# A change to a kernel

A Trainium2 kernel in raw Bass. Each change is traced through the code before it is run; then its result is given, and at the end why.

## The inputs

From the reference program:

~~~python
D_MODEL = 1024
BATCH = 1
SEQ = 256
DEPTH = 2
HEAD_DIM = D_MODEL // 8
DILATED_CONFIGS = ((128, 1), (512, 4), (2048, 16))
N_GROUPS = len(DILATED_CONFIGS)
N_SLOT_HEADS = 4
N_ATTN_HEADS = N_GROUPS * N_SLOT_HEADS
QKV_WIDTH = 3 * N_ATTN_HEADS * HEAD_DIM
ATTN_WIDTH = N_SLOT_HEADS * HEAD_DIM
N_MEM = 256
N_MEM_HEADS = 4
MEM_WIDTH = N_MEM_HEADS * HEAD_DIM
N_FOURIER_GROUPS = 4
FOURIER_GROUP_DIM = HEAD_DIM
FOURIER_WIDTH = N_FOURIER_GROUPS * FOURIER_GROUP_DIM
MIX_WIDTH = ATTN_WIDTH + MEM_WIDTH
D_FF = ((8 * D_MODEL // 3 + 255) // 256) * 256
N_EXPERTS = 8
TOP_K = 2
D_FF_EXPERT = 7 * D_MODEL // 2
ALPHA = (2.0 * DEPTH) ** 0.25
BETA = (8.0 * DEPTH) ** -0.25
LN_EPS = 1e-5
NEG_INF = -1e30
N_EVEN = (DEPTH + 1) // 2
N_ODD = DEPTH // 2
kernel_name = "hybrid_dilated_fourier_memory_moe_encoder"
~~~

The reference program's inputs, by name, type and shape:

~~~text
x: float32 [1, 256, 1024]
mem: float32 [1, 256, 1024]
a_w_in: float32 [1, 1024, 5120]
a_w_mem_kv: float32 [1, 1024, 1024]
a_w_out: float32 [1, 1024, 1024]
a_ln1_g: float32 [1, 1024]
a_ln1_b: float32 [1, 1024]
a_ffn_gate: float32 [1, 1024, 2816]
a_ffn_up: float32 [1, 1024, 2816]
a_ffn_down: float32 [1, 2816, 1024]
a_ln2_g: float32 [1, 1024]
a_ln2_b: float32 [1, 1024]
b_w_in: float32 [1, 1024, 1024]
b_fourier_g: float32 [1, 4, 128]
b_w_mem_kv: float32 [1, 1024, 1024]
b_w_out: float32 [1, 1024, 1024]
b_ln1_g: float32 [1, 1024]
b_ln1_b: float32 [1, 1024]
b_router_w: float32 [1, 1024, 8]
b_router_b: float32 [1, 8]
b_moe_gate: float32 [1, 8, 1024, 3584]
b_moe_up: float32 [1, 8, 1024, 3584]
b_moe_down: float32 [1, 8, 3584, 1024]
b_ln2_g: float32 [1, 1024]
b_ln2_b: float32 [1, 1024]
~~~

## The kernel

This version passes the check below. Parts that the changes do not touch are left out, as marked.

~~~python
import concourse.bass as bass
from concourse import mybir
from contextlib import ExitStack
def hybrid_encoder(nc, t):
    f32, f32r, i32 = mybir.dt.float32, mybir.dt.float32r, mybir.dt.int32
    ALU, ACT, AX = mybir.AluOpType, mybir.ActivationFunctionType, mybir.AxisListType
    P = 128
    _, S, D = t["x"].shape
    TT = S // P
    KC = D // P
    NM = t["mem"].shape[1]
    HD = D // 8
    NS = 4
    NG = 3
    AW = NS * HD
    FF = t["a_ffn_gate"].shape[2]
    NE, FE = t["b_moe_gate"].shape[1], t["b_moe_gate"].shape[3]
    PW = 512
    UNIT = 2048
    SCALE = float(HD) ** -0.5
# ... lines 21 to 23 left out
    NH = NG * NS
    assert (P, TT, KC, NM, AW) == (128, 2, 8, S, PW)
    PANEL = KC * PW // UNIT
    PROJ = t["a_w_in"].shape[2] // PW
    U_MEM_A = 0
    U_MEM_B = U_MEM_A + 2 * PANEL
    U_IN_A = U_MEM_B + 2 * PANEL
    U_OUT_A = U_IN_A + PROJ * PANEL
    U_FFN = U_OUT_A + 2 * PANEL
# ... lines 33 to 35 left out
    U_FFN_DOWN = U_FFN + FULL * 2 * PANEL + 2
    FCH = FF // P
    U_IN_B = U_FFN_DOWN + FCH // 2
    U_OUT_B = U_IN_B + 2 * PANEL
    U_MOE = U_OUT_B + 2 * PANEL
# ... lines 41 to 44 left out
    R = 6
    RD = 3
    CAP = P
    ctx = ExitStack()
    with ctx:
        base = (nc.sbuf_base + 31) // 32 * 32
        SLOT = UNIT * 4
        def at(name, shape, dt, off):
            return nc.alloc_sbuf_tensor_at(name, shape, dt, offset=base + off)
        RAW = at("RAW", [P, R, UNIT], f32, 0)
        HI = at("HI", [P, R, UNIT], f32r, R * SLOT)
        EXT = (R + RD) * SLOT
        EXT2 = EXT + RD * SLOT
        LOD = at("LOD", [P, RD, UNIT], f32r, EXT2)
        LOE = at("LOE", [P, RD, UNIT], f32r, EXT2 + RD * SLOT)
        REST0 = EXT2 + 2 * RD * SLOT
        EXTB = EXT2 + RD * SLOT
        QKT = at("QKT", [P, 2 * NH, S], f32, EXT)
# ... lines 63 to 79 stand in the diff
        MIXH = at("MIXH", [P, KC, S], f32r, REST0 + 8192)
        MIXL = at("MIXL", [P, KC, S], f32r, REST0 + 16384)
        M0 = REST0 + 24576
# ... lines 83 to 89 stand in the diff
        HB = at("HB", [P, TT, PW], f32, M0 + 12288)
        M1 = M0 + 16384
        QMT = at("QMT", [P, NS, S], f32, M1)
        KMT = [at("KMT0", [P, NS, S], f32, M1 + 4096), at("KMT1", [P, NS, S], f32, M1 + 8192)]
        VM = [at("VM0", [P, TT, PW], f32, M1 + 12288), at("VM1", [P, TT, PW], f32, M1 + 16384)]
        C0 = M1 + 20480
        IDN = at("IDN", [P, P], f32, C0)
        SM = at("SM", [P, 320], f32, C0 + 512)
        XG = at("XG", [P, TT, D], f32, REST0 + 8192)
        XEH = at("XEH", [P, KC, CAP], f32r, M0)
        XEL = at("XEL", [P, KC, CAP], f32r, M0 + 4096)
        ESIG = at("ESIG", [P, PW], f32, M0 + 8192)
        EH = at("EH", [P, PW], f32, M0 + 10240)
        EHTH = at("EHTH", [P, PW // P, CAP], f32r, M0 + 12288)
        EHTL = at("EHTL", [P, PW // P, CAP], f32r, M0 + 14336)
        YH = at("YH", [P, D], f32r, M1)
        YL = at("YL", [P, D], f32r, M1 + 4096)
        CURS = at("CURS", [P, TT, CAP], f32r, M1 + 8192)
# ... lines 108 to 111 left out
        RTL = at("RTL", [P, KC, S], f32r, M0 + 8192)
        RW = at("RW", [P, KC, NE], f32, M1)
        RWP = at("RWP", [P, KC, P], f32r, M1 + 4096)
        LT = at("LT", [2 * NE, S], f32, M1 + 8192)
# ... lines 116 to 125 left out
        CG = at("CG", [P, 1], f32, M1 + 12064)
        LNG4 = at("LNG4", [P, D], f32, M1 + 12288)
        LNB4 = at("LNB4", [P, D], f32, M1 + 16384)
        MX, NMX, SUM, RSUM = SM[:, 0:2], SM[:, 2:4], SM[:, 4:6], SM[:, 6:8]
        MXB, NMXB, SUMB, RSUMB = SM[:, 8:10], SM[:, 10:12], SM[:, 12:14], SM[:, 14:16]
# ... lines 131 to 133 left out
        FBN = SM[:, 72:120].rearrange("p (g s) -> p g s", g=8)
        FMV = SM[:, 120:136].rearrange("p (g s) -> p g s", g=8)
        FVE, FRS = SM[:, 136:144], SM[:, 144:152]
        PS = ctx.enter_context(nc.psum_tensor("PS", [P, 8, PW], f32))
# ... lines 138 to 142 left out
        used = sem("used")
        x_in, mem_in, idn_in, mask_in = sem("x_in"), sem("mem_in"), sem("idn_in"), sem("mask_in")
        ln_in, b_in, r_in, ln4_in, out_done = sem("ln_in"), sem("b_in"), sem("r_in"), sem("ln4_in"), sem("out_done")
        tp_done = sem("tp_done")
        th_done = sem("th_done")
        tp_free = sem("tp_free")
        pan_free = sem("pan_free")
        sc_done, sc_free, mx_done, ex_done = sem("sc_done"), sem("sc_free"), sem("mx_done"), sem("ex_done")
        pn_done, ptp_done, pt_done = sem("pn_done"), sem("ptp_done"), sem("pt_done")
        o_done, oh_done, ol_done = sem("o_done"), sem("oh_done"), sem("ol_done")
# ... lines 153 to 155 left out
        fa_done, fac_done = sem("fa_done"), sem("fac_done")
        xs_done, rw_done, lg_done = sem("xs_done"), sem("rw_done"), sem("lg_done")
# ... lines 158 to 165 left out
        fyh_done, fyl_done, fscat_done = sem("fyh_done"), sem("fyl_done"), sem("fscat_done")
        shift_done = sem("shift_done")
        v_chain = sem("v_chain")
        block = ctx.enter_context(nc.Block())
        def rows(w, k0, k1, c0, cn):
# ... lines 171 to 184 stand in the diff
            dense_units.append(rows(w[0], 0, KC, FULL * PW, REST))
        for n in range(FCH // 2):
# ... lines 187 to 194 stand in the diff
                w = t["b_moe_down"][0, e, bass.ds(p * PW + h * 2 * P, 2 * P), :]
                return w.rearrange("(c p) n -> p c n", p=P)
            w = t["b_moe_gate" if kind == "gate" else "b_moe_up"]
            return w[0, e, 4 * h * P:(4 * h + 4) * P, bass.ds(p * PW, PW)].rearrange("(c p) n -> p c n", p=P)
# ... lines 199 to 206 left out
        F_MEM, F_X = 0, 4
        F_K = 8
# ... lines 209 to 216 left out
        def fill_view(f, dst):
            c, w = dst.shape[1], dst.shape[2]
            return fbank(f)[:, 0:c * w].rearrange("p (c w) -> p c w", w=w)
        KPAN = {0: (0, KMT[0]), 2: (1, KMT[1])}
        for n in range(6):
# ... lines 222 to 240 stand in the diff
                sp.dma_start(RAW[:, u % R].rearrange("p (c n) -> p c n", c=c), src).then_inc(raw_in[u % R], 16)
            def load(ub, kind, e, p, h, o):
                sp.wait_ge(lo_done, ub + (o - R + 1))
                s, _turn = slot_of(o)
                c = 2 if kind == "down" else 4
                sp.dma_start(RAW[:, s].rearrange("p (c n) -> p c n", c=c),
                             expert_unit(kind, e, p, h)).then_inc(raw_in[s], 16)
# ... lines 248 to 261 left out
            sp.wait_ge(route_done, 1)
            n_pass = sp.value_load(NP_[0:1, 0:1], min_val=1, max_val=2)
            with sp.If(n_pass > 1):
                with sp.Fori(0, NE) as e:
# ... lines 266 to 277 stand in the diff
            for k, (g, b, s, n) in enumerate(norms):
                gp.wait_ge(s, n)
                gp.dma_start(LNG[:, :], t[g][0].partition_broadcast(P)).then_inc(ln_in, 16)
                gp.dma_start(LNB[:, :], t[b][0].partition_broadcast(P)).then_inc(ln_in, 16)
                if k == 1:
                    gp.wait_ge(x_done, 4)
                    gp.dma_start(DFTP[:, :, :], t["c_dftp"]).then_inc(b_in, 16)
                    gp.dma_start(DFTC[:, :, :], t["c_dftc"]).then_inc(b_in, 16)
# ... lines 286 to 295 left out
        def _(act):
            def hi(u):
                act.wait_ge(raw_in[u % R], 16 * (u // R + 1))
                if u >= RD:
                    act.wait_ge(used, u - RD + 1)
                nc.scalar.activation(HI[:, u % RD], RAW[:, u % R], ACT.Copy).then_inc(hi_done, 1)
            def hi_fill(f, dst):
                act.wait_ge(tp_done, f + 1)
                nc.scalar.activation(dst, fill_view(f, dst), ACT.Copy).then_inc(th_done, 1)
            def hi_fills(f0, dst):
                for j in range(2 * TT):
                    tt, k = divmod(j, 2)
                    hi_fill(f0 + j, dst[:, 4 * k:4 * k + 4, tt * P:(tt + 1) * P])
            def panel_out(n, dst, lo_bank):
                u = 2 * n if n < PAN_B else U_IN_B + 2 * (n - PAN_B)
                act.wait_ge(used, u + PANEL)
# ... lines 312 to 343 stand in the diff
            def hi_first(o):
                s, turn = slot_of(o)
                act.wait_ge(raw_in[s], turn * 16)
                nc.scalar.activation(HI[:, split_slot(o)], RAW[:, s], ACT.Copy).then_inc(hi_done, 1)
# ... lines 348 to 365 stand in the diff
            def sigmoids(p, w):
                act.wait_ge(used, U_FFN + 4 * p + (2 if p < FULL else 1))
                if p > 0:
                    act.wait_ge(h_done, p)
# ... lines 370 to 385 left out
            hi(U_FFN_DOWN + 2)
            hi(U_FFN_DOWN + 3)
            hidden_hi(FULL, 2)
            for u in range(U_FFN_DOWN + 4, U_IN_B + RD):
# ... lines 390 to 415 stand in the diff
            act.wait_ge(used, U_MOE)
            hi_first(RD)
            deviations(2)
            hi_first(RD + 1)
            hi_fills(F_X3, RTH)
            hi_first(RD + 2)
            act.wait_ge(x_done, 6)
            nc.scalar.activation(X[:, :, :], XG[:, :, :], ACT.Copy, scale=ALPHA).then_inc(xs_done, 1)
            act.wait_ge(le_done, 1)
            nc.scalar.activation(RS[:, 3], RS[:, 3], ACT.Exp).then_inc(ex8_done, 1)
# ... lines 426 to 435 left out
            def y_hi(done):
                for half in range(2):
                    nc.scalar.activation(YH[:, half * PW:(half + 1) * PW], PS[:, 2 + half], ACT.Copy,
                                         scale=CG[:, 0:1]).then_inc(done, 1)
# ... lines 440 to 494 left out
        def _(dve):
            chain = [0]
            def link(ins):
                mark(ins)
                settle()
            def mark(ins):
                chain[0] += 1
                ins.then_inc(v_chain, 1)
            def settle(n=None):
                dve.wait_ge(v_chain, chain[0] if n is None else n)
            def lo(u):
                dve.wait_ge(hi_done, u + 1)
                nc.vector.tensor_tensor(LOD[:, u % RD], RAW[:, u % R], HI[:, u % RD].bitcast(f32),
                                        ALU.subtract).then_inc(lo_done, 1)
            def lo_fills(f0, hi_t, lo_t, k0=0, c=4, n=2 * TT):
                for j in range(n):
                    tt, k = divmod(j, 2) if n == 2 * TT else (j, k0)
                    f = f0 + j
                    s0 = next(b for b in sorted(TH, reverse=True) if b <= f)
                    sl = (slice(None), slice(4 * k, 4 * k + c), slice(tt * P, (tt + 1) * P))
                    dve.wait_ge(th_done, TH[s0] + f - s0 + 1)
                    nc.vector.tensor_tensor(lo_t[sl], fill_view(f, lo_t[sl]), hi_t[sl].bitcast(f32),
                                            ALU.subtract).then_inc(tp_free, 1)
            def transposed_panel(f0, dst):
                for b in range(2):
# ... lines 520 to 579 stand in the diff
                dve.wait_ge(used, units)
                for tt in range(TT):
                    x = X[:, tt, half * PW:(half + 1) * PW]
                    mark(nc.vector.scalar_tensor_tensor(out=x, in0=x, scalar=ALPHA, in1=PS[:, half_bank(half, tt)],
                                                        op0=ALU.mult, op1=ALU.add))
                for tt in range(TT):
                    settle(chain[0] - TT + 1)
                    stats(tt, half)
            def norm(k, gain, bias, dst):
# ... lines 589 to 594 left out
                for tt in range(TT):
                    mark(nc.vector.scalar_tensor_tensor(out=X[:, tt, :], in0=X[:, tt, :], scalar=MV[:, tt, 0:1],
                                                        in1=gain[:, :], op0=ALU.subtract, op1=ALU.mult))
                    if tt == 0:
                        dve.wait_ge(sd_done, k + 1)
                        link(nc.vector.reciprocal(RSTD, RSTD))
                for tt in range(TT):
                    settle()
                    nc.vector.scalar_tensor_tensor(out=dst[:, tt, :], in0=X[:, tt, :], scalar=RSTD[:, tt:tt + 1],
                                                   in1=bias[:, :], op0=ALU.mult, op1=ALU.add).then_inc(x_done, 1)
# ... lines 605 to 624 stand in the diff
            lo_fills(F_X1, XTH, XTL)
            def gated(p, w):
                dve.wait_ge(sig_done, TT * (p + 1))
                nc.vector.tensor_tensor(SIG[:, :, 0:w], PS[:, 0:2, 0:w], SIG[:, :, 0:w], ALU.mult).then_inc(gs_done, 1)
            def hidden(p, w):
                dve.wait_ge(used, U_FFN + 4 * p + (4 if p < FULL else 2))
# ... lines 631 to 633 left out
                nc.vector.tensor_tensor(HB[:, :, 0:w], PS[:, 2:4, 0:w], SIG[:, :, 0:w], ALU.mult).then_inc(h_done, 1)
# ... lines 635 to 653 left out
            for u in range(U_FFN_DOWN + 4, U_IN_B + 2):
                lo(u)
            for half in range(2):
                residual(half, U_IN_B)
# ... lines 658 to 693 stand in the diff
            link(nc.vector.memset(POSC[:, :, 0, :], -1.0))
            nc.vector.memset(POSC[:, :, 1, :], 0.0).then_inc(acc_done, 4)
            dve.wait_ge(acc_done, 4)
            lo_first(RD)
            logit, rank, sel, ex, top = (RS[:, i] for i in (0, 1, 2, 3, 4))
            dve.wait_ge(lg_done, 1)
            nc.vector.tensor_copy(LT[:, :], PS[0:2 * NE, 0, 0:S]).then_inc(lt_done, 1)
# ... lines 701 to 843 left out
        def _(pe):
# ... lines 845 to 848 left out
            def fills(f0, src, n=2 * TT):
                for j in range(n):
                    tt, k = divmod(j, 2)
                    fill(f0 + j, [src[:, tt, (4 * k + i) * P:(4 * k + i + 1) * P] for i in range(4)])
# ... lines 853 to 861 left out
            def unit(u, xh, xl, k0, c, banks, first, last):
                w = UNIT // c
                n = w // len(banks)
                wh = HI[:, u % RD].rearrange("p (c n) -> p c n", c=c)
                wl = LOD[:, u % RD].rearrange("p (c n) -> p c n", c=c)
                pe.wait_ge(lo_done, u + 1)
                for i in range(c):
                    for half in range(len(banks)):
                        for tt in range(TT):
                            tok, col = slice(tt * P, (tt + 1) * P), slice(half * n, (half + 1) * n)
                            ins = three(PS[:, banks[half] + tt, 0:n], xh[:, k0 + i, tok], xl[:, k0 + i, tok],
                                        wh[:, i, col], wl[:, i, col], first and i == 0, last and i == c - 1)
                ins.then_inc(used, 1)
            def first_panel(u, f0, src, n_norm, bank, xh=XTH, xl=XTL):
# ... lines 876 to 882 left out
                for tt in range(TT):
                    pe.wait_ge(tp_free, f0 + 2 * tt + 2)
                    tok = slice(tt * P, (tt + 1) * P)
                    for c in range(KC):
                        h, i = divmod(c, 4)
                        wh = HI[:, (u + h) % RD].rearrange("p (c n) -> p c n", c=4)[:, i, :]
                        wl = LOD[:, (u + h) % RD].rearrange("p (c n) -> p c n", c=4)[:, i, :]
                        ins = three(PS[:, bank + tt], xh[:, c, tok], xl[:, c, tok], wh, wl, c == 0, c == KC - 1)
                        if tt == TT - 1 and i == 3:
                            ins.then_inc(used, 1)
# ... lines 893 to 951 stand in the diff
                    pe.wait_ge(pan_free, n - 1)
# ... lines 953 to 969 stand in the diff
                    fill(F_H + 2 * p + tt, [HB[:, tt, i * P:(i + 1) * P] for i in range(c)])
            for p in range(FULL):
                if p > 0:
                    pe.wait_ge(gs_done, p)
# ... lines 974 to 994 left out
            for g in range(NS):
                if g == 2:
                    pe.wait_ge(pan_free, PAN_B + 2)
                for tt in range(TT):
                    last = nc.tensor.matmul(PS[:, g], UF[:, tt, g * HD:(g + 1) * HD], DFTP[:, tt, :],
                                            start=(tt == 0), stop=(tt == TT - 1))
                last.then_inc(fa_done, 1)
# ... lines 1002 to 1020 stand in the diff
            for c in range(KC):
                nc.tensor.matmul(PS[:, 0, 0:S], RWP[:, c, :], RTH[:, c, :], start=(c == 0), stop=False)
                last = nc.tensor.matmul(PS[:, 0, 0:S], RWP[:, c, :], RTL[:, c, :], start=False, stop=(c == KC - 1))
            last.then_inc(lg_done, 1)
            pe.wait_ge(lt_done, 1)
            for tt in range(TT):
                last = nc.tensor.transpose(PS[:, 1, tt * 2 * NE:(tt + 1) * 2 * NE], LT[:, tt * P:(tt + 1) * P],
                                           IDN[0:2 * NE, 0:2 * NE])
            last.then_inc(ltt_done, 1)
# ... lines 1030 to 1039 left out
            def gather(cur):
                pe.wait_ge(cur_done, cur)
                for c in range(KC):
                    for tt in range(TT):
                        last = nc.tensor.matmul(PS[:, 5 + c // 4, (c % 4) * P:(c % 4 + 1) * P],
# ... lines 1045 to 1048 left out
            def scatter(done):
                for i in range(4):
                    tt, half = divmod(i, 2)
# ... lines 1052 to 1137 left out
            pe.wait_ge(fyl_done, 2)
            scatter(fscat_done)
def _constants(shapes):
    import numpy as np
    s, p = shapes["x"][1], 128
# ... lines 1143 to 1155 stand in the diff
    norm = 1.0 / np.sqrt(s * hd)
    dftc = np.stack([np.cos(cang) * norm, -np.sin(cang) * norm], 1).astype(np.float32)
    idx = np.arange(p)
    tri = (idx[:, None] < idx[None, :]).astype(np.float32)
    e = np.arange(8)
# ... lines 1161 to 1185 left out
~~~

## The check

Each version is built for the chip and then run in the instruction-level simulator with its race detector on. The run must end, and the outputs must be finite and agree with the reference within bounds. A version can fail by a data race, a semaphore race, a deadlock, NaN or inf, wrong values, a read of memory that it has not written, or a refusal by the build. The simulator fills memory that was never written with NaN and refuses most reads of bytes that still belong to an earlier tile.

## Change 1, to the kernel above

~~~diff
--- before.py
+++ after.py
@@ -63,17 +63,17 @@
         V = at("V", [P, TT, NG * AW], f32, EXTB)
         TAIL = EXTB + TT * NG * AW * 4
         STG = at("STG", [P, 2, TT, PW], f32, TAIL)
-        PT = at("PT", [P, NG * TT, S], f32, TAIL)
-        MASK = at("MASK", [P, TT, NG, S], f32, TAIL + 6144)
+        PT = at("PT", [P, 8, P], f32, TAIL)
+        MASK = at("MASK", [P, TT, PW], f32, TAIL + 8192)
         HTH = at("HTH", [P, FCH, S], f32r, EXT)
         HTL = at("HTL", [P, FCH, S], f32r, EXTB)
         UF = at("UF", [P, TT, PW], f32, EXT)
         DFTP = at("DFTP", [P, TT, 2 * S], f32, EXT + 4096)
         DFTC = at("DFTC", [P, 2, P], f32, EXT + 8192)
-        FA = at("FA", [P, 2, 2 * S], f32, EXT + 9216)
-        FG = at("FG", [P, AW], f32, EXT + 13312)
-        STGB = at("STGB", [P, TT, PW], f32, EXTB)
-        PTB = at("PTB", [P, TT, S], f32, EXTB + 4096)
+        FA = at("FA", [P, NS, 2 * S], f32, EXT + 9216)
+        FG = at("FG", [P, AW], f32, EXT + 17408)
+        STGB = at("STGB", [P, TT, PW], f32, EXTB + 2 * SLOT)
+        PTB = at("PTB", [P, 4, P], f32, EXTB + 2 * SLOT + 4096)
         X = at("X", [P, TT, D], f32, REST0)
         XTH = at("XTH", [P, KC, S], f32r, REST0 + 8192)
         XTL = at("XTL", [P, KC, S], f32r, REST0 + 16384)
@@ -83,7 +83,7 @@
         MEMX = at("MEMX", [P, TT, D], f32, RD * 0 + EXT)
         MTH = at("MTH", [P, KC, S], f32r, M0)
         MTL = at("MTL", [P, KC, S], f32r, M0 + 8192)
-        PR = at("PR", [P, 2, TT, NG * S], f32, M0)
+        PR = at("PR", [P, 2, TT, PW], f32, M0)
         LNG = at("LNG", [P, D], f32, M0)
         LNB = at("LNB", [P, D], f32, M0 + 4096)
         SIG = at("SIG", [P, TT, PW], f32, M0 + 8192)
@@ -171,14 +171,15 @@
             return w[k0 * P:k1 * P, bass.ds(c0, cn)].rearrange("(c p) n -> p c n", p=P)
         def panel_units(w, c0):
             return [rows(w, 4 * h, 4 * h + 4, c0, PW) for h in range(PANEL)]
+        def out_units(w):
+            return [rows(w, 4 * h, 4 * h + 4, n * PW, PW) for h in range(2) for n in range(2)]
         dense_units = []
         for w in (t["a_w_mem_kv"], t["b_w_mem_kv"]):
             for n in range(2):
                 dense_units += panel_units(w[0], n * PW)
         for n in range(PROJ):
             dense_units += panel_units(t["a_w_in"][0], n * PW)
-        for n in range(2):
-            dense_units += panel_units(t["a_w_out"][0], n * PW)
+        dense_units += out_units(t["a_w_out"][0])
         for n in range(FULL):
             dense_units += panel_units(t["a_ffn_gate"][0], n * PW) + panel_units(t["a_ffn_up"][0], n * PW)
         for w in (t["a_ffn_gate"], t["a_ffn_up"]):
@@ -187,8 +188,7 @@
             dense_units.append(rows(t["a_ffn_down"][0], 2 * n, 2 * n + 2, 0, D))
         for n in range(2):
             dense_units += panel_units(t["b_w_in"][0], n * PW)
-        for n in range(2):
-            dense_units += panel_units(t["b_w_out"][0], n * PW)
+        dense_units += out_units(t["b_w_out"][0])
         assert len(dense_units) == U_MOE
         def expert_unit(kind, e, p, h):
             if kind == "down":
@@ -222,19 +222,48 @@
             KPAN[4 + n] = (2 + n, QKT[:, NS * n:NS * n + NS])
         KPAN[13] = (8, QMT)
         PAN_OUT_A, PAN_B, PAN_OUT_B = 14, 14, 16
-        JOBS = [("slot", h, h, NG) for h in range(NS)] + [("mem0", h, NS + h, 1) for h in range(NS)]
-        JOBS += [("mem1", h, NS + h, 1) for h in range(NS)]
+        JOBS = [("slot", h, h) for h in range(NS)] + [("mem0", h, NS + h) for h in range(NS)]
+        JOBS += [("mem1", h, NS + h) for h in range(NS)]
+        JOBS_A, JOBS_B = range(0, 2 * NS), range(2 * NS, 3 * NS)
+        def width(j):
+            return PW if JOBS[j][0] == "slot" else S
+        def blocks(j):
+            out = [(tt, kt * P) for kt in range(TT) for tt in range(TT)]
+            if JOBS[j][0] == "slot":
+                out += [(tt, grp * P) for grp in (2, 3) for tt in range(TT)]
+            return out
+        def score_bank(j, tt):
+            if j in JOBS_A:
+                return PS[:, 2 * (j % 2) + tt, 0:width(j)]
+            return PS[:, 4 + j % 2, tt * S:(tt + 1) * S]
+        def scores_of(j):
+            if j in JOBS_A:
+                return PS[:, 2 * (j % 2):2 * (j % 2) + 2, 0:width(j)]
+            return PS[:, 4 + j % 2].rearrange("p (t s) -> p t s", t=TT)
+        def prob_blocks(j):
+            if j in JOBS_A:
+                return PS[:, 4:6].rearrange("p b n -> p (b n)")[:, 0:len(blocks(j)) * P]
+            return PS[:, 6]
+        def prob_sbuf(j):
+            return (PT if j in JOBS_A else PTB)[:, 0:len(blocks(j)), :].rearrange("p b n -> p (b n)")
         O_FOURIER = 2 * NS
         def o_index(j):
             return j if j < O_FOURIER else j + NS
+        def out_bank(i):
+            if i < O_FOURIER:
+                return PS[:, 6 + i % 2, 0:S]
+            if i < O_FOURIER + NS:
+                return PS[:, i - O_FOURIER, 0:S]
+            return PS[:, 7, (i % 2) * S:(i % 2 + 1) * S]
         def half_bank(half, tt):
             return half * 2 + tt
         @block.sync
         def _(sp):
             sp.dma_start(IDN[:, :], t["c_ident"]).then_inc(idn_in, 16)
-            sp.dma_start(MEMX[:, :, :], t["mem"][0].rearrange("(t p) d -> p t d", p=P)).then_inc(mem_in, 16)
-            sp.dma_start(X[:, :, :], t["x"][0].rearrange("(t p) d -> p t d", p=P)).then_inc(x_in, 16)
+            sp.dma_start(MEMX[:, :, :], t["mem"][0].rearrange("(p t) d -> p t d", t=TT)).then_inc(mem_in, 16)
             for u, src in enumerate(dense_units):
+                if u == 2:
+                    sp.dma_start(X[:, :, :], t["x"][0].rearrange("(p t) d -> p t d", t=TT)).then_inc(x_in, 16)
                 if u >= R:
                     sp.wait_ge(lo_done, u - R + 1)
                 c = src.shape[1]
@@ -266,12 +295,12 @@
                     expert(1, e)
             for tt in range(TT):
                 sp.wait_ge(x_done, 6 + tt + 1)
-                sp.dma_start(t["out"][0, tt * P:(tt + 1) * P, :], X[:, tt, :]).then_inc(out_done, 16)
+                sp.dma_start(t["out"][0].rearrange("(p t) d -> p t d", t=TT)[:, tt, :], X[:, tt, :]).then_inc(out_done, 16)
             sp.wait_ge(out_done, 16 * TT)
         @block.gpsimd
         def _(gp):
-            gp.wait_ge(tp_free, F_K + 2 * 8)
-            gp.dma_start(MASK[:, :, :, :], t["c_mask"]).then_inc(mask_in, 16)
+            gp.wait_ge(used, 4)
+            gp.dma_start(MASK[:, :, :], t["c_mask"]).then_inc(mask_in, 16)
             norms = [("a_ln1_g", "a_ln1_b", ol_done, 2 * NS),
                      ("a_ln2_g", "a_ln2_b", x_done, 2),
                      ("b_ln1_g", "b_ln1_b", ol_done, 4 * NS)]
@@ -312,32 +341,23 @@
                 if n in KPAN and KPAN[n][0] >= 2:
                     act.wait_ge(tp_done, F_K + 2 * (KPAN[n][0] - 1))
                 nc.scalar.activation(dst, PS[:, lo_bank:lo_bank + 2], ACT.Copy).then_inc(pan_free, 1)
-            def attention(jobs):
-                def exps(j):
-                    act.wait_ge(mx_done, j + 1)
-                    b, w = j % 2, JOBS[j][3] * S
-                    nmx, total = (NMX, SUM) if b == 0 else (NMXB, SUMB)
-                    for tt in range(TT):
-                        nc.scalar.activation(PR[:, b, tt, 0:w], PR[:, b, tt, 0:w], ACT.Exp, bias=nmx[:, tt:tt + 1],
-                                             scale=SCALE, accum_out=total[:, tt:tt + 1]).then_inc(ex_done, 1)
-                def probs_t(j):
-                    act.wait_ge(ptp_done, j + 1)
-                    if j > 0:
-                        act.wait_ge(o_done, o_index(j - 1) + 1)
-                    g = JOBS[j][3]
-                    dst = PTB if j >= O_FOURIER else PT
-                    nc.scalar.activation(dst[:, 0:g * TT, :].rearrange("p a s -> p (a s)"),
-                                         PS[:, 3:6].rearrange("p b n -> p (b n)")[:, 0:g * TT * S],
-                                         ACT.Copy).then_inc(pt_done, 1)
-                exps(jobs[0])
-                for j in jobs:
-                    probs_t(j)
-                    if j + 1 in jobs:
-                        exps(j + 1)
-                    mix_hi(o_index(j), JOBS[j][2])
+            def exps(j):
+                act.wait_ge(mx_done, j + 1)
+                b, w = j % 2, width(j)
+                nmx, total = (NMX, SUM) if b == 0 else (NMXB, SUMB)
+                for tt in range(TT):
+                    nc.scalar.activation(PR[:, b, tt, 0:w], PR[:, b, tt, 0:w], ACT.Exp, bias=nmx[:, tt:tt + 1],
+                                         scale=SCALE, accum_out=total[:, tt:tt + 1]).then_inc(ex_done, 1)
+            def probs_t(j):
+                act.wait_ge(ptp_done, j + 1)
+                if j > 0:
+                    act.wait_ge(o_done, o_index(j - 1) + 1)
+                nc.scalar.activation(prob_sbuf(j), prob_blocks(j), ACT.Copy).then_inc(pt_done, 1)
+            def job_hi(j):
+                mix_hi(o_index(j), JOBS[j][2])
             def mix_hi(i, chunk):
                 act.wait_ge(o_done, i + 1)
-                nc.scalar.activation(MIXH[:, chunk, :], PS[:, 6 + i % 2, 0:S], ACT.Copy).then_inc(oh_done, 1)
+                nc.scalar.activation(MIXH[:, chunk, :], out_bank(i), ACT.Copy).then_inc(oh_done, 1)
             def deviations(k):
                 act.wait_ge(var_done, k + 1)
                 nc.scalar.activation(RSTD, VE, ACT.Sqrt).then_inc(sd_done, 1)
@@ -348,18 +368,27 @@
             hi_fills(F_MEM, MTH)
             for u in range(RD):
                 hi(u)
-            hi_fills(F_X, XTH)
             for n in range(PAN_B):
                 hi(2 * n + 3)
                 hi(2 * n + 4)
+                if n == 0:
+                    hi_fills(F_X, XTH)
                 if n in KPAN:
                     panel_out(n, STG[:, KPAN[n][0] % 2], 2 * (n % 2))
                 elif n in (1, 3):
                     panel_out(n, VM[n // 2][:, :, :], 2 * (n % 2))
                 else:
                     panel_out(n, V[:, :, (n - 10) * PW:(n - 9) * PW], 2 * (n % 2))
-            attention(range(0, 2 * NS))
-            for u in range(U_OUT_A + RD, U_FFN + RD):
+            exps(0)
+            exps(1)
+            for j in JOBS_A:
+                probs_t(j)
+                job_hi(j)
+                if j + 2 in JOBS_A:
+                    exps(j + 2)
+                if j == JOBS_A[-2]:
+                    hi(U_OUT_A + RD)
+            for u in range(U_OUT_A + RD + 1, U_FFN + RD):
                 hi(u)
             deviations(0)
             hi_fills(F_X1, XTH)
@@ -390,26 +419,32 @@
                 hi(u)
             deviations(1)
             hi_fills(F_X2, XTH)
-            for u in (U_IN_B + 3, U_IN_B + 4):
-                hi(u)
+            hi(U_IN_B + 3)
             panel_out(PAN_B, UF[:, :, :], 0)
-            hi(U_IN_B + 5)
+            hi(U_IN_B + 4)
             act.wait_ge(fvar_done, 1)
             nc.scalar.activation(FRS, FVE, ACT.Sqrt).then_inc(fsd_done, 1)
+            hi(U_IN_B + 5)
             hi(U_IN_B + 6)
             panel_out(PAN_B + 1, STGB[:, :, :], 2)
             for g in range(NS):
                 act.wait_ge(fa_done, g + 1)
-                if g >= 2:
-                    act.wait_ge(o_done, O_FOURIER + g - 1)
-                nc.scalar.activation(FA[:, g % 2], PS[:, g], ACT.Copy).then_inc(fac_done, 1)
-                if g >= 1:
-                    mix_hi(O_FOURIER + g - 1, g - 1)
-            mix_hi(O_FOURIER + NS - 1, NS - 1)
-            attention(range(2 * NS, 3 * NS))
-            hi(U_MOE - 1)
-            for o in range(RD):
-                hi_first(o)
+                nc.scalar.activation(FA[:, g], PS[:, g], ACT.Copy).then_inc(fac_done, 1)
+            b0 = JOBS_B[0]
+            exps(b0)
+            for g in range(NS):
+                mix_hi(O_FOURIER + g, g)
+            exps(b0 + 1)
+            for j in JOBS_B:
+                probs_t(j)
+                job_hi(j)
+                if j + 2 in JOBS_B:
+                    exps(j + 2)
+                if j == b0:
+                    hi(U_MOE - 1)
+                elif j in (b0 + 1, b0 + 2):
+                    hi_first(j - b0 - 1)
+            hi_first(RD - 1)
             act.wait_ge(r_in, 80)
             act.wait_ge(rw_done, 1)
             nc.scalar.activation(RWP[:, :, 0:NE], RW[:, :, :], ACT.Copy).then_inc(rw_done, 1)
@@ -520,60 +555,43 @@
                     dve.wait_ge(tp_done, f0 + b + 1)
                     d = dst[:, 2 * b:2 * b + 2, :]
                     nc.vector.tensor_copy(d, fill_view(f0 + b, d)).then_inc(tp_free, 1)
-            def attention(jobs):
-                def scores(j):
-                    kind, h, _, g = JOBS[j]
-                    b = j % 2
-                    flat = PS[:, 0:3].rearrange("p b n -> p (b n)")
-                    dve.wait_ge(sc_done, j + 1)
-                    if j >= 2:
-                        dve.wait_ge(ptp_done, j - 1)
-                    if kind == "slot":
-                        if j == 0:
-                            dve.wait_ge(mask_in, 16)
-                        for i in range(NG):
-                            slope = 2.0 ** (-(i * NS + h + 1) * 8.0 / NH)
-                            ins = nc.vector.scalar_tensor_tensor(
-                                out=PR[:, b, :, i * S:(i + 1) * S], in0=MASK[:, :, i, :], scalar=slope / SCALE,
-                                in1=flat.rearrange("p (t g s) -> p t g s", t=TT, g=NG)[:, :, i, :],
-                                op0=ALU.mult, op1=ALU.add)
-                            link(ins) if i < NG - 1 else ins.then_inc(sc_free, 1)
-                    else:
-                        nc.vector.tensor_copy(PR[:, b, :, 0:S], flat[:, 0:TT * S].rearrange("p (t s) -> p t s", t=TT)
-                                              ).then_inc(sc_free, 1)
-                def maxima(j):
-                    b, w = j % 2, JOBS[j][3] * S
-                    mx, nmx = (MX, NMX) if b == 0 else (MXB, NMXB)
-                    dve.wait_ge(sc_free, j + 1)
-                    link(nc.vector.tensor_reduce(mx, PR[:, b, :, 0:w], AX.X, ALU.max))
-                    nc.vector.tensor_scalar(nmx, mx, -SCALE, None, ALU.mult).then_inc(mx_done, 1)
-                def normalise(j):
-                    b, w = j % 2, JOBS[j][3] * S
-                    total, r = (SUM, RSUM) if b == 0 else (SUMB, RSUMB)
-                    dve.wait_ge(ex_done, TT * (j + 1))
-                    link(nc.vector.reciprocal(r, total))
-                    for tt in range(TT):
-                        nc.vector.tensor_scalar(PR[:, b, tt, 0:w], PR[:, b, tt, 0:w], r[:, tt:tt + 1], None,
-                                                ALU.mult).then_inc(pn_done, 1)
-                scores(jobs[0])
-                maxima(jobs[0])
-                for j in jobs:
-                    if j + 1 in jobs:
-                        scores(j + 1)
-                    normalise(j)
-                    if j + 1 in jobs:
-                        maxima(j + 1)
-                    if j - 1 in jobs:
-                        mix_lo(o_index(j - 1), JOBS[j - 1][2])
-                mix_lo(o_index(jobs[-1]), JOBS[jobs[-1]][2])
+            def scores(j):
+                kind, h, _ = JOBS[j]
+                dst = PR[:, j % 2, :, 0:width(j)]
+                dve.wait_ge(sc_done, j + 1)
+                if j >= 2:
+                    dve.wait_ge(ptp_done, j - 1)
+                if kind == "slot":
+                    if j == 0:
+                        dve.wait_ge(mask_in, 16)
+                    nc.vector.scalar_tensor_tensor(out=dst, in0=MASK[:, :, :], in1=scores_of(j),
+                                                   scalar=2.0 ** (-(h + 1) * 8.0 / NH) / SCALE,
+                                                   op0=ALU.mult, op1=ALU.add).then_inc(sc_free, 1)
+                else:
+                    nc.vector.tensor_copy(dst, scores_of(j)).then_inc(sc_free, 1)
+            def maxima(j):
+                mx, nmx = (MX, NMX) if j % 2 == 0 else (MXB, NMXB)
+                dve.wait_ge(sc_free, j + 1)
+                link(nc.vector.tensor_reduce(mx, PR[:, j % 2, :, 0:width(j)], AX.X, ALU.max))
+                nc.vector.tensor_scalar(nmx, mx, -SCALE, None, ALU.mult).then_inc(mx_done, 1)
+            def normalise(j):
+                b, w = j % 2, width(j)
+                total, r = (SUM, RSUM) if b == 0 else (SUMB, RSUMB)
+                dve.wait_ge(ex_done, TT * (j + 1))
+                link(nc.vector.reciprocal(r, total))
+                for tt in range(TT):
+                    nc.vector.tensor_scalar(PR[:, b, tt, 0:w], PR[:, b, tt, 0:w], r[:, tt:tt + 1], None,
+                                            ALU.mult).then_inc(pn_done, 1)
+            def job_lo(j):
+                mix_lo(o_index(j), JOBS[j][2])
+            def mix_lo(i, chunk):
+                dve.wait_ge(oh_done, i + 1)
+                nc.vector.tensor_tensor(MIXL[:, chunk, :], out_bank(i), MIXH[:, chunk, :].bitcast(f32),
+                                        ALU.subtract).then_inc(ol_done, 1)
             def lo_first(o):
                 dve.wait_ge(hi_done, U_MOE + o + 1)
                 nc.vector.tensor_tensor(lo_slot(split_slot(o)), RAW[:, slot_of(o)[0]], HI[:, split_slot(o)].bitcast(f32),
                                         ALU.subtract).then_inc(lo_done, 1)
-            def mix_lo(i, chunk):
-                dve.wait_ge(oh_done, i + 1)
-                nc.vector.tensor_tensor(MIXL[:, chunk, :], PS[:, 6 + i % 2, 0:S], MIXH[:, chunk, :].bitcast(f32),
-                                        ALU.subtract).then_inc(ol_done, 1)
             def stats(tt, half):
                 mark(nc.vector.bn_stats(BN[:, tt, 6 * half:6 * half + 6], X[:, tt, half * PW:(half + 1) * PW]))
             def residual(half, units):
@@ -605,20 +623,30 @@
             lo_fills(F_MEM, MTH, MTL)
             for u in range(RD):
                 lo(u)
-            lo_fills(F_X, XTH, XTL)
             for n in range(PAN_B):
-                if n > 0 and n - 1 in KPAN:
-                    lo(2 * n + 3)
-                    lo(2 * n + 4)
+                lo(2 * n + 3)
+                lo(2 * n + 4)
+                if n == 0:
+                    lo_fills(F_X, XTH, XTL)
+                elif n - 1 in KPAN:
                     transposed_panel(F_K + 2 * KPAN[n - 1][0], KPAN[n - 1][1])
-                else:
-                    lo(2 * n + 3)
-                    lo(2 * n + 4)
+            scores(0)
+            maxima(0)
             transposed_panel(F_K + 2 * KPAN[PAN_B - 1][0], KPAN[PAN_B - 1][1])
-            attention(range(0, 2 * NS))
-            lo(U_OUT_A + 3)
+            scores(1)
+            normalise(0)
+            maxima(1)
+            for j in JOBS_A:
+                if j + 1 in JOBS_A:
+                    normalise(j + 1)
+                if j + 2 in JOBS_A:
+                    scores(j + 2)
+                    maxima(j + 2)
+                if j == JOBS_A[-1]:
+                    lo(U_OUT_A + RD)
+                job_lo(j)
             lo(U_OUT_A + 4)
-            residual(0, U_OUT_A + 2)
+            residual(0, U_OUT_A + 3)
             lo(U_OUT_A + 5)
             residual(1, U_OUT_A + 4)
             norm(0, LNG, LNB, X)
@@ -658,36 +686,53 @@
             norm(1, LNG, LNB, X)
             lo_fills(F_X2, XTH, XTL)
             lo(U_IN_B + 2)
+            nc.vector.memset(RWP[:, :, :].bitcast(f32), 0.0).then_inc(rw_done, 1)
             lo(U_IN_B + 3)
-            lo(U_IN_B + 4)
             uv = UF[:, :, :].rearrange("p t (g c) -> p (t g) c", c=HD)
             dve.wait_ge(pan_free, PAN_B + 1)
             for i in range(TT * NS):
-                link(nc.vector.bn_stats(FBN[:, i, :], uv[:, i, :]))
-                link(nc.vector.bn_aggr(FMV[:, i, :], FBN[:, i, :]))
+                mark(nc.vector.bn_stats(FBN[:, i, :], uv[:, i, :]))
+            settle()
+            for i in range(TT * NS):
+                mark(nc.vector.bn_aggr(FMV[:, i, :], FBN[:, i, :]))
+            settle()
             nc.vector.tensor_scalar(FVE, FMV[:, :, 1], EPS, None, ALU.add).then_inc(fvar_done, 1)
-            lo(U_IN_B + 5)
             dve.wait_ge(fsd_done, 1)
             link(nc.vector.reciprocal(FRS, FRS))
             for i in range(TT * NS):
-                link(nc.vector.tensor_scalar(uv[:, i, :], uv[:, i, :], FMV[:, i, 0:1], FRS[:, i:i + 1],
+                mark(nc.vector.tensor_scalar(uv[:, i, :], uv[:, i, :], FMV[:, i, 0:1], FRS[:, i:i + 1],
                                              ALU.subtract, ALU.mult))
             dve.wait_ge(b_in, 48)
+            settle()
             for tt in range(TT):
                 nc.vector.tensor_tensor(UF[:, tt, :], UF[:, tt, :], FG[:, :], ALU.mult).then_inc(un_done, 1)
-            lo(U_IN_B + 6)
+            for u in range(U_IN_B + 4, U_OUT_B + RD):
+                lo(u)
             transposed_panel(F_QB, QMT)
+            b0 = JOBS_B[0]
+            scores(b0)
+            maxima(b0)
+            scores(b0 + 1)
+            normalise(b0)
+            maxima(b0 + 1)
             for g in range(NS):
                 mix_lo(O_FOURIER + g, g)
-            attention(range(2 * NS, 3 * NS))
-            lo(U_MOE - 1)
-            residual(0, U_OUT_B + 2)
-            for o in range(RD):
-                lo_first(o)
-            nc.vector.memset(RWP[:, :, :].bitcast(f32), 0.0).then_inc(rw_done, 1)
+            for j in JOBS_B:
+                if j + 1 in JOBS_B:
+                    normalise(j + 1)
+                if j + 2 in JOBS_B:
+                    scores(j + 2)
+                    maxima(j + 2)
+                if j == b0 + 1:
+                    lo(U_MOE - 1)
+                elif j > b0 + 1:
+                    lo_first(j - b0 - 2)
+                job_lo(j)
+            lo_first(RD - 1)
             dve.wait_ge(rw_done, 2)
             nc.vector.tensor_tensor(RWP[:, :, NE:2 * NE], RW[:, :, :], RWP[:, :, 0:NE].bitcast(f32),
                                     ALU.subtract).then_inc(rw_done, 1)
+            residual(0, U_OUT_B + 3)
             residual(1, U_OUT_B + 4)
             norm(2, LNG, LNB, XG)
             lo_fills(F_X3, RTH, RTL)
@@ -893,59 +938,53 @@
             def panel(u, xh, xl, bank):
                 unit(u, xh, xl, 0, 4, (bank,), True, False)
                 unit(u + 1, xh, xl, 4, 4, (bank,), False, True)
-            def attention(jobs, vals):
-                flat = PS[:, 0:3].rearrange("p b n -> p (b n)")
-                flat_t = PS[:, 3:6].rearrange("p b n -> p (b n)")
-                def scores(j):
-                    kind, h, _, g = JOBS[j]
-                    if j > 0:
-                        pe.wait_ge(sc_free, j)
-                    for tt in range(TT):
-                        for i in range(g):
-                            if kind == "slot":
-                                q, k = QKT[:, i * NS + h, :], QKT[:, NH + i * NS + h, :]
-                            else:
-                                q, k = QMT[:, h, :], KMT[0 if kind == "mem0" else 1][:, h, :]
-                            o = (tt * g + i) * S
-                            last = nc.tensor.matmul(flat[:, o:o + S], q[:, tt * P:(tt + 1) * P], k, start=True, stop=True)
-                    last.then_inc(sc_done, 1)
-                def probs_t(j):
-                    g = JOBS[j][3]
-                    pe.wait_ge(pn_done, TT * (j + 1))
-                    if j > 0:
-                        pe.wait_ge(pt_done, j)
-                    for a in range(g * TT):
+            def scores(j):
+                kind, h, _ = JOBS[j]
+                if j >= 2:
+                    pe.wait_ge(sc_free, j - 1)
+                for tt in range(TT):
+                    out, tok = score_bank(j, tt), slice(tt * P, (tt + 1) * P)
+                    if kind == "slot":
+                        nc.tensor.matmul(out[:, 0:S], QKT[:, h, tok], QKT[:, NH + h, :], start=True, stop=True)
+                        for grp in (1, 2):
+                            last = nc.tensor.matmul(out[:, (grp + 1) * P:(grp + 2) * P], QKT[:, grp * NS + h, tok],
+                                                    QKT[:, NH + grp * NS + h, tok], start=True, stop=True)
+                    else:
+                        last = nc.tensor.matmul(out, QMT[:, h, tok], KMT[0 if kind == "mem0" else 1][:, h, :],
+                                                start=True, stop=True)
+                last.then_inc(sc_done, 1)
+            def probs_t(j):
+                pe.wait_ge(pn_done, TT * (j + 1))
+                if j > 0:
+                    pe.wait_ge(pt_done, j)
+                for b, (tt, col) in enumerate(blocks(j)):
+                    last = nc.tensor.transpose(prob_blocks(j)[:, b * P:(b + 1) * P], PR[:, j % 2, tt, col:col + P],
+                                               IDN[:, :])
+                last.then_inc(ptp_done, 1)
+            def values(j):
+                kind, h, _ = JOBS[j]
+                i = o_index(j)
+                pe.wait_ge(pt_done, j + 1)
+                if i >= 2:
+                    pe.wait_ge(ol_done, i - 1)
+                out, probs, cols = out_bank(i), prob_sbuf(j), slice(h * HD, (h + 1) * HD)
+                for kt in range(TT):
+                    v = V[:, kt, cols] if kind == "slot" else VM[0 if kind == "mem0" else 1][:, kt, cols]
+                    last = nc.tensor.matmul(out, v, probs[:, kt * S:(kt + 1) * S], start=(kt == 0),
+                                            stop=(kind != "slot" and kt == TT - 1))
+                if kind == "slot":
+                    for grp in (1, 2):
                         for tt in range(TT):
-                            last = nc.tensor.transpose(flat_t[:, a * S + tt * P:a * S + (tt + 1) * P],
-                                                       PR[:, j % 2, tt, a * P:(a + 1) * P], IDN[:, :])
-                    last.then_inc(ptp_done, 1)
-                def values(j):
-                    kind, h, _, g = JOBS[j]
-                    i = o_index(j)
-                    pe.wait_ge(pt_done, j + 1)
-                    if i >= 2:
-                        pe.wait_ge(ol_done, i - 1)
-                    src = PTB if j >= O_FOURIER else PT
-                    for a in range(g * TT):
-                        grp, kt = divmod(a, TT)
-                        last = nc.tensor.matmul(PS[:, 6 + i % 2, 0:S], vals(kind, kt, grp, h), src[:, a, :],
-                                                start=(a == 0), stop=(a == g * TT - 1))
-                    last.then_inc(o_done, 1)
-                scores(jobs[0])
-                for j in jobs:
-                    if j + 1 in jobs:
-                        scores(j + 1)
-                    probs_t(j)
-                    values(j)
-            def values_of(kind, kt, grp, h):
-                if kind == "slot":
-                    return V[:, kt, grp * AW + h * HD:grp * AW + (h + 1) * HD]
-                return VM[0 if kind == "mem0" else 1][:, kt, h * HD:(h + 1) * HD]
+                            b = 2 * (grp + 1) + tt
+                            v = V[:, tt, grp * AW + h * HD:grp * AW + (h + 1) * HD]
+                            last = nc.tensor.matmul(out[:, tt * P:(tt + 1) * P], v, probs[:, b * P:(b + 1) * P],
+                                                    start=False, stop=(grp == 2 and tt == TT - 1))
+                last.then_inc(o_done, 1)
+            def out_unit(u0, k):
+                unit(u0 + k, MIXH, MIXL, 4 * (k // 2), 4, (2 * (k % 2),), k < 2, k >= 2)
             pe.wait_ge(idn_in, 16)
             pe.wait_ge(mem_in, 16)
             fills(F_MEM, MEMX)
-            pe.wait_ge(x_in, 16)
-            fills(F_X, X)
             pe.wait_ge(tp_free, F_MEM + 4)
             for n in range(PAN_B):
                 if n >= 2:
@@ -953,17 +992,34 @@
                 if n == 4:
                     pe.wait_ge(tp_free, F_X + 4)
                 panel(2 * n, MTH if n < 4 else XTH, MTL if n < 4 else XTL, 2 * (n % 2))
+                if n == 0:
+                    pe.wait_ge(x_in, 16)
+                    fills(F_X, X)
                 if n - 1 in KPAN:
                     k = KPAN[n - 1][0]
                     pe.wait_ge(pan_free, n)
                     panel_fills(F_K + 2 * k, STG[:, k % 2])
+            pe.wait_ge(tp_free, F_K + 2 * 8)
+            pe.wait_ge(pan_free, PAN_B - 1)
+            scores(0)
             pe.wait_ge(pan_free, PAN_B)
+            scores(1)
             panel_fills(F_K + 2 * KPAN[PAN_B - 1][0], STG[:, KPAN[PAN_B - 1][0] % 2])
             pe.wait_ge(tp_free, F_K + 2 * 9)
-            attention(range(0, 2 * NS), values_of)
+            for j in JOBS_A:
+                if j == JOBS_A[-1]:
+                    pe.wait_ge(ol_done, NS)
+                    pe.wait_ge(sc_free, 2 * NS)
+                    out_unit(U_OUT_A, 0)
+                probs_t(j)
+                if j == JOBS_A[-1]:
+                    out_unit(U_OUT_A, 1)
+                if j + 2 in JOBS_A:
+                    scores(j + 2)
+                values(j)
             pe.wait_ge(ol_done, 2 * NS)
-            for half in range(2):
-                panel(U_OUT_A + 2 * half, MIXH, MIXL, half_bank(half, 0))
+            out_unit(U_OUT_A, 2)
+            out_unit(U_OUT_A, 3)
             def hidden_fills(p, c):
                 pe.wait_ge(h_done, p + 1)
                 for tt in range(TT):
@@ -1002,19 +1058,28 @@
             pe.wait_ge(pan_free, PAN_B + 2)
             panel_fills(F_QB, STGB)
             pe.wait_ge(tp_free, F_QB + 2)
+            b0 = JOBS_B[0]
+            scores(b0)
+            scores(b0 + 1)
             for g in range(NS):
-                i = O_FOURIER + g
                 pe.wait_ge(fac_done, g + 1)
-                if g >= 2:
-                    pe.wait_ge(ol_done, i - 1)
                 for half in range(2):
-                    last = nc.tensor.matmul(PS[:, 6 + i % 2, 0:S], DFTC[:, half, :], FA[:, g % 2, half * S:(half + 1) * S],
-                                            start=(half == 0), stop=(half == 1))
+                    last = nc.tensor.matmul(out_bank(O_FOURIER + g), DFTC[:, half, :],
+                                            FA[:, g, half * S:(half + 1) * S], start=(half == 0), stop=(half == 1))
                 last.then_inc(o_done, 1)
-            attention(range(2 * NS, 3 * NS), values_of)
+            for j in JOBS_B:
+                if j == b0 + 1:
+                    pe.wait_ge(ol_done, O_FOURIER + NS)
+                    out_unit(U_OUT_B, 0)
+                elif j == b0 + 3:
+                    out_unit(U_OUT_B, 1)
+                probs_t(j)
+                if j + 2 in JOBS_B:
+                    scores(j + 2)
+                values(j)
             pe.wait_ge(ol_done, 4 * NS)
-            for half in range(2):
-                panel(U_OUT_B + 2 * half, MIXH, MIXL, half_bank(half, 0))
+            out_unit(U_OUT_B, 2)
+            out_unit(U_OUT_B, 3)
             first_panel(None, F_X3, XG, 2, None)
             pe.wait_ge(rw_done, 3)
             pe.wait_ge(tp_free, F_X3 + 4)
@@ -1143,13 +1208,17 @@
     hd, tiles = shapes["x"][2] // 8, shapes["x"][1] // 128
     pos = np.arange(s)
     gap = np.abs(pos[:, None] - pos[None, :])
-    mask = np.full((p, tiles, 3, s), -1e30, np.float32)
+    order = pos.reshape(p, tiles).T
+    mask = np.full((p, tiles, 4 * p), -1e30, np.float32)
     for g, (window, dilation) in enumerate(((128, 1), (512, 4), (2048, 16))):
         seen = (gap % dilation == 0) & (gap <= window // 2)
-        m = np.where(seen, -gap, -1e30).astype(np.float32)
+        m = np.where(seen, -gap * 2.0 ** (-8.0 * g / 3), -1e30)
         for tt in range(tiles):
-            mask[:, tt, g] = m[tt * p:(tt + 1) * p]
+            keys = order.reshape(-1) if g == 0 else order[tt]
+            first = 0 if g == 0 else (g + 1) * p
+            mask[:, tt, first:first + len(keys)] = m[np.ix_(order[tt], keys)]
     ang = 2 * np.pi * (np.outer(pos, pos) % s) / s
+    ang = ang[np.ix_(order.reshape(-1), order.reshape(-1))]
     both = np.concatenate([np.cos(ang), np.sin(ang)], 1).astype(np.float32)
     ch = np.arange(hd)
     cang = 2 * np.pi * (np.outer(ch, ch) % hd) / hd
~~~

### Trace

1. Hunks in order.
 - Layout: PT, MASK, FA, FG, STGB, PTB and PR are resized or moved.
 - Weights: `out_units` orders output weights K-half first.
 - Jobs: 512-wide slot jobs; new bank helpers `score_bank`, `prob_blocks`, `out_bank`.
 - SP: tokens load and store as `(p t)`; X is issued at u == 2.
 - GpSimd: the mask waits on `used` 4.
 - ACT: flattened attention loops; hi units and `hi_first` move into the loops.
 - DVE: the same; the RWP memset is earlier, marks are batched, `residual` thresholds become +3 and +4.
 - PE: new scores, transposes, values; `out_unit` interleaved.
 - Constants: permuted mask and DFT.

2. Layout bytes. V takes EXTB..+12288, so TAIL = EXTB+12288. STG is 8192, MASK 4096 at TAIL+8192, ending at EXTB+24576 = REST0 exactly. MASK no longer overlaps STG, so the weaker mask wait loses nothing visible. PT (4096) covers STG[:,0], which panel 13 (k=8, 8%2=0) fills. PE transposes that panel, then waits `tp_free, F_K + 2 * 9` before `probs_t(0)`; ACT writes PT only after `ptp_done`. Closed. FA ends at EXT+17408, where FG starts; FG ends at EXT+19456.

3. Are the permuted tokens consistent? Row p of tile tt is token 2p+tt, and `order = pos.reshape(p, tiles).T` agrees. Dilations 4 and 16 allow only equal parity, hence the same tile, so 256+128+128 = 512 columns suffice. The old slope exponent -(i*4+h+1)*8/12 factors into -8i/3 in the mask and -(h+1)*8/12 in `scalar`. The DFT is permuted on both axes and the output is stored the same way. Values are right.

4. Block indices. `blocks` gives b = 2*kt+tt for group 0, then 4+tt and 6+tt; `values` reads `2 * (grp + 1) + tt` = 4+tt, 6+tt. The first matmul starts over 256 columns; later ones have `start=False`, so the bits are set and they add. The stop flag lands only on the final slice; the Trainium skill's PSUM page says it has no observable effect on hardware.

5. Start-up order. PANEL = 2, PROJ = 10, so U_OUT_A = 28, U_FFN = 32. At n = 0 ACT runs hi(3) (used ≥ 1), hi(4) (used ≥ 2), then the X fills; PE runs panel 0 first, needing lo_done 1 and 2, then the X fills. DVE matches. At n = 13, hi(30) needs used ≥ 28, all panels. No cycle.

6. Attention A. Scores use banks 0,1 (even j) and 2,3 (odd). `scores(0)` follows pan_free 13 (panel 12 drained), `scores(1)` follows 14. At j = 0: DVE normalises job 1 from `exps(1)`, issued before ACT's loop; `scores(2)` waits sc_free 1; `values(0)` waits pt_done 1. Middle, j = 4: `scores(6)` waits sc_free 5. PR reuse waits `ptp_done, j - 1`. Output banks 6 and 7 alternate, and `ol_done, i - 1` frees the same bank's earlier item. Every bank hand-over is covered.

7. Early output units. At j = 7 PE waits ol_done 4 (chunks 0..3) and sc_free 8 before unit 28 in banks 0,1; unit 29 goes to 2,3. ACT's hi(31) waits used ≥ 29, which unit 28 supplies; lo(31) precedes `job_lo(7)`; unit 31 needs lo_done 32. `residual(0, U_OUT_A + 3)` covers units 28 and 30, the two for half 0. Good.

8. Fourier and early writes. FA now has four slots; Fourier outputs go to banks 0..3 after `fac_done` of that bank. `out_unit(U_OUT_B, 0)` waits ol_done 12, after all Fourier reads. The early RWP memset covers M1+4096..8192 = KMT0; B jobs use KMT1. The mapping of `split_slot` is left out. `hi(U_MOE - 1)` needs used ≥ U_OUT_B+1, which PE supplies at j = 9 before `probs_t(9)`, so no deadlock. Batched statistics settle before their readers.

9. Banks in attention B: scores 4 and 5, transposes 6, outputs `PS[:, 7, (i % 2) * S:(i % 2 + 1) * S]`. Both output buffers now sit in bank 7. Is the read of item i-1 finished before PE writes item i? At j = 9, i = 13: `pe.wait_ge(ol_done, i - 1)` waits 12, the four Fourier items plus A's eight. Item 12's low half, `job_lo(8)`, raises ol_done to 13, which is not awaited.

10. Could another chain order `job_lo(8)`? DVE at j = 8 issues normalise(9), scores(10), maxima(10), then job_lo(8). PE's `probs_t(9)` needs pn_done 20 from normalise(9), earlier than job_lo(8). `scores(11)` on PE needs sc_free 10, earlier. pt_done 10 comes from ACT, which issued job_hi(8), exps(10) (mx_done 11, from maxima(10), again earlier) and hi(U_MOE-1). So ACT's read is ordered through its FIFO queue, but DVE's is not.

11. The same at j = 10: DVE places `lo(U_MOE - 1)`, 2048 elements, between maxima(11) and job_lo(9), while values(10) asks only ol_done 13. At j = 11, `lo_first(0)` delays job_lo(10), and values(11) asks 14. A DVE read of one half of bank 7 can meet a PE write of the other half, on all four quadrants. The Trainium skill's PSUM page says TensorE writing a bank and quadrant while VectorE reads it raises a collision even at disjoint columns. The former `6 + i % 2` kept these apart.

12. Remaining places: `prob_blocks` in bank 6 is guarded by pt_done; score banks 4,5 by sc_free. MASK with one PSUM operand is legal on VectorE. LNG over PR waits ol_done 16.

13. Weighing. Values, space and progress hold in the printed lines. The one fault is the unordered bank-7 sharing in attention B between PE `values(j)` and DVE `job_lo(j-1)`. The byte ranges are disjoint, so a check by bytes alone would let it through; a check by bank would report it. The forecast is a PSUM bank conflict.

Verdict before the run: it fails with a data race (chance of passing: 39 in 100).

### Result

The version failed with a data race.

~~~text
PsumBankConflict: PSUM bank conflict (core 0): PE WRITE(PS) and the earlier DVE READ(PS) both use PSUM bank 7, partitions 0-31, and nothing orders them: the earlier instruction is DVE instruction #269 and engine PE is only synchronized with DVE instructions through #268.
Prior Instruction I-2018 : DVE TensorTensor wait:S[oh_done]>=13 out=[dt.float32r@MIXL_71_set+1024:[[2048, 128], [1, 256]]] in=[dt.float32@PS_set+3584:[[4096, 128], [1, 256]], dt.float32@MIXH_70_set+1024:[[2048, 128], [1, 256]]] op=AluOpType.subtract  update:S[ol_done]++1
Current Instruction I-4953 :  PE Matmult wait:S[ol_done]>=12 out=[dt.float32@PS_set+3840:[[4096, 128], [1, 256]]] in=[dt.float32@PTB_66_set:[[512, 128], [1, 256]], dt.float32@VM1_84_set+128:[[1024, 128], [1, 128]]] start_tensor_calc=True stop_tensor_calc=False tile_size=(128, 128) tile_position=(0, 0) 
~~~

## Trying a fix

Steps 9 to 11 found it: PE I-4953 is the first `values(9)` matmul, i = 13, waiting `ol_done` 12; DVE I-2018 is `job_lo(8)`, waiting `oh_done` 13. Both use bank 7, so each B output must wait for the preceding item's low read.

~~~diff
--- before.py
+++ after.py
@@ -967,5 +967,5 @@
                 pe.wait_ge(pt_done, j + 1)
                 if i >= 2:
-                    pe.wait_ge(ol_done, i - 1)
+                    pe.wait_ge(ol_done, i if j in JOBS_B else i - 1)
                 out, probs, cols = out_bank(i), prob_sbuf(j), slice(h * HD, (h + 1) * HD)
                 for kt in range(TT):
~~~

Items 13, 14 and 15 now wait for `ol_done` 13, 14 and 15, which also follow ACT's reads through `oh_done`. Before those low reads DVE needs only scores already issued and `used` U_OUT_B + 1, supplied before `probs_t(9)`, so no cycle appears. Item 12 waits for the four Fourier reads, which need no B output. Main risk: a second fault hidden behind the first, likely in the early expert slots. Chance of passing: 81 in 100.

The patched version passed the check.

The run confirms that the patch cures the bank-7 sharing under this check; it was not run on a chip. It gives up the overlap of `values(j)` with the previous low read. "each B output must wait" is too wide: item 11 is in bank 3, so item 12's wait for 12 is extra order. "needs only scores" is false: `scores(11)` also waits for `ptp_done` 10, given before `values(9)`. The expert-slot risk guessed at left-out lines.

## Why change 1 failed

The rule comes from the message, and the Trainium skill's PSUM page agrees: a TensorE write and a VectorE read overlapping in one bank and quadrant collide even at disjoint columns, and the read mostly returns wrong data. Before the change the same wait sufficed, because `PS[:, 6 + i % 2, 0:S]` put item i-1 in the other bank. A run on a chip would go wrong if the accesses overlapped in time (not run).

The trace in hindsight. The forecast before the first run was right. Steps 9 and 10 decided it: the wait in `values(9)` leaves out item 12, and no other chain orders `job_lo(8)`. Step 11's later pairs recount: `values(10)` waits 13 while `job_lo(9)` gives 14; `values(11)` waits 14 while `job_lo(10)` gives 15 (not run unguarded, and cured by the same wait).

Step 12 is incomplete: "LNG over PR waits ol_done 16" holds for `b_ln1_g`; `a_ln1_g`, after attention A, waits for `2 * NS` = 8.

Step 8 left `split_slot` open because its lines are left out. The reported write in `values(9)` comes before any `hi_first` in ACT's order, so the failing run does not test it; the patched version shows no fault there under this check.

To carry over. When outputs that alternated between two PSUM banks are packed into halves of one bank, recount each wait per bank: a wait that guards only the item before last does not protect a VectorE or ScalarE read of the last item, on the same partitions, from the next TensorE write, unless another chain orders the two.
